# A change to a kernel

A Trainium2 kernel in raw Bass. Each change is traced through the code before it is run; then its result is given, and at the end why.

## The inputs

From the reference program:

~~~python
D_MODEL = 1024
BATCH = 1
SEQ = 512
DEPTH = 2
N_EVEN = (DEPTH + 1) // 2
N_ODD = DEPTH // 2
D_PLE = 256
EPS = 1e-6
CONV_GROUPS = 8
CONV_GROUP_DIM = 64
CONV_DIM = CONV_GROUPS * CONV_GROUP_DIM
CONV_WIDTH = 3
GMLP_HEADS = 8
GMLP_HEAD_DIM = 64
GMLP_DIM = GMLP_HEADS * GMLP_HEAD_DIM
GMLP_CHUNK = 128
EVEN_IN = 3 * CONV_DIM + 2 * GMLP_DIM
EVEN_MIX = CONV_DIM + GMLP_DIM
MLA_HEADS = 8
MLA_NOPE = 64
MLA_ROPE = 32
MLA_V = 64
MLA_QK = MLA_NOPE + MLA_ROPE
Q_LORA = 384
KV_LORA = 256
ROPE_THETA = 10000.0
ATTN_BLOCK = 128
MLSTM_HEADS = 4
MLSTM_QK = 64
MLSTM_V = 128
MLSTM_CHUNK = 64
ODD_IN = Q_LORA + KV_LORA + MLA_ROPE + 2 * MLSTM_HEADS * MLSTM_QK + 2 * MLSTM_HEADS * MLSTM_V + 2 * MLSTM_HEADS
ODD_MIX = MLA_HEADS * MLA_V + MLSTM_HEADS * MLSTM_V
D_FF = -(-8 * D_MODEL // (3 * 256)) * 256
DEPTH_2 = 1
GLA_HEADS = 4
GLA_DK_HEAD = 64
GLA_DV_HEAD = 128
GLA_DK = GLA_HEADS * GLA_DK_HEAD
GLA_DV = GLA_HEADS * GLA_DV_HEAD
GLA_GATE_RANK = 16
GLA_GATE_TAU = 16.0
def setup_inputs(seed=0):
    out = dict(first_inputs(seed))
    for name, value in second_inputs(seed + 1).items():
        if name != "x":
            out[name + "_2"] = value
    return out
def setup_inputs(seed=0):
    import zlib
    import numpy as np
    out = dict(_drawn_inputs(seed))
    spreads = {}
    factors = {'g_ple': 3.712,
     'ev_g_v': 3.423,
     'od_g_qa': 8.0,
     'od_g_kva': 7.628,
     'od_g_q': 8.0,
     'od_g_k': 8.0,
     'od_g_mh': 17.177,
     'gla_b_gate_2': 4.566,
     'gla_norm_2': 29.222,
     'swa_sinks_2': 64.0,
     'ffn_conv_b_2': 24.192,
     'norm_mix_pre_2': 3.241,
     'norm_mix_post_2': 6.798,
     'norm_ffn_pre_2': 4.791,
     'norm_ffn_post_2': 7.002,
     'gla_w_gate_up_2': 2.787,
     'pool_scale_2': 8.0,
     'w_branch_swa_2': 3.461}
    for name, (base, spread) in spreads.items():
        noise = np.random.default_rng([zlib.crc32(name.encode()), seed]).standard_normal(out[name].shape)
        drawn = base * np.exp(spread * noise) if base else spread * noise
        out[name] = __import__('jax').numpy.asarray(drawn.astype(out[name].dtype))
    for name, factor in factors.items():
        out[name] = (out[name] * factor).astype(out[name].dtype)
    return out
~~~

## The kernel

This version passes the check below. Parts that the changes do not touch are left out, as marked.

~~~python
from contextlib import ExitStack
import concourse.bass as bass
from concourse import mybir
F32 = mybir.dt.float32
F32R = mybir.dt.float32r
I32 = mybir.dt.int32
BF16 = mybir.dt.bfloat16
U32 = mybir.dt.uint32
ALU = mybir.AluOpType
ACT = mybir.ActivationFunctionType
AX_X = mybir.AxisListType.X
P = 128
T = 512
NT = T // P
# ... lines 15 to 20 left out
SLOTS = 4
LAST_ON_POOL = 5
SLOT = 9 * P
DOWN = (8, 7, 7)
BANKS = 4
# ... lines 26 to 29 left out
STAGES = [
# ... lines 31 to 36 left out
    ("norm_ple0", 0, 0, 2),
    ("norm_mix1", 0, 0, 2),
# ... lines 39 to 45 stand in the diff
    ("ple1", 10, 16, 0),
# ... lines 47 to 62 left out
COLS = {}
# ... lines 64 to 87 left out
        self.banks, self.full, self.done = banks, full, done
    def bank(self, n):
        return self.banks[n % BANKS]
    def wait_full(self, eng, n, more=0):
        eng.wait_ge(self.full[n % BANKS], more + n // BANKS + 1)
    def wait_done(self, eng, n, more=0):
        eng.wait_ge(self.done[n % BANKS], more + n // BANKS + 1)
    def wait_free(self, eng, n, more=0):
        if n >= BANKS:
            eng.wait_ge(self.done[n % BANKS], more + n // BANKS)
class Steps:
    def __init__(self, eng, sem):
        self.eng, self.sem, self.n = eng, sem, 0
    def did(self, ins):
        ins.then_inc(self.sem, 1)
        self.n = self.n + 1
    def settle(self):
        self.eng.wait_ge(self.sem, self.n)
# ... lines 106 to 108 left out
MLSTM_HEADS = 4
MLA_HEADS = 8
GLA_HEADS = 4
LEVELS = 8
# ... lines 113 to 118 stand in the diff
TWO_PI = 2 * PI
ROUND = 12582912.0
TURN_PARTS = (6.28125, 0.0019350051879882812, 3.0199159795074593e-07)
def ffn_units(up, down):
    order = [(part, 2 * j + b) for j in range(DC // 2) for part in range(len(DOWN)) for b in range(2)]
    return ([("out", up, i) for i in range(2 * FC)]
            + [("out" if part == len(DOWN) - 1 else "half", f"{down}_{part}", c) for part, c in order])
def fm(array, n, at=0):
    return [("out", array, at + i) for i in range(n)]
def tm(array, at=0):
# ... lines 129 to 164 left out
def swa_order():
    order = []
# ... lines 167 to 183 left out
TOKEN_ORDER = [("rows", 0)] + [("weights", h) for h in range(MLSTM_HEADS)] + [(part, a) for part in ("inter", "keys") for a in range(2)]
def beside_head(n):
    if n == 0:
        return [("scores", h) for h in range(MLSTM_HEADS)]
    if n == 1:
# ... lines 189 to 200 stand in the diff
    order = [("mo", 0)] + [("scores", part) for part in range(3)]
    for n in range(MLA_HEADS):
        if n + 1 < MLA_HEADS:
            order += [("scores", 3 * n + 3 + part) for part in range(3)]
        order += [("mo", c) for c, half in MO_HALVES.get(n, []) if half == 0]
    return order
def mla_order():
    order = [("q", 0), ("k", 0), ("q", 1), ("k", 1)]
# ... lines 209 to 218 stand in the diff
        def sb(name, shape, dt=F32):
            return ctx.enter_context(nc.sbuf_tensor("s_" + name, shape, dt))
        def sem(name):
            return ctx.enter_context(nc.semaphore(name))
# ... lines 223 to 226 left out
        ring = sb("ring", [P, SLOTS, SLOT])
        ring_low = nc.alloc_sbuf_tensor_at("s_ring_low", [P, SLOTS, SLOT], F32R, offset=ring_at)
        ring_high = sb("ring_high", [P, SLOTS, SLOT], F32R)
# ... lines 230 to 239 left out
        zero = sb("zero", [P, 1])
        ident = sb("ident", [P, P])
# ... lines 242 to 273 left out
        ple_p, at = region(A, DC, T)
        sums_ple, at = region(at, T)
# ... lines 276 to 278 left out
        ws, at = region(Y_END, 8, P)
        z_pad, at = region(at, 2, 2 + T)
        u_t, at = region(at, NT, 512)
        v_t, at = region(at, NT, 512)
        v_sq, at = region(at, 2, 512)
        mixed, at = region(at, NT, 512)
        g_v, at = region(at, 512)
        r2_row, at = region(at, T)
        b_col, at = region(at, 8)
        b_rows = arena[0:8, at:at + P]
        lat_q, at = halves_of("lat_q", Y_END, 3)
        lat_kv, LAT_END = halves_of("lat_kv", at, 2)
        k_t, _ = region(Y_END, NT, 768)
        qT, at = region(LAT_END - 4 * T, 2, T)
        kT, at = region(at, 2, T)
        mq, at = region(at, 2, T)
        mk, _ = region(at, 2, T)
        state, _ = region(at, 2, (NT - 1) * VX)
        state = state.rearrange("p a (c e) -> p a c e", c=NT - 1)
        mo, at = region(at + 2 * T, MLSTM_HEADS, T)
        pair_of = mo[0:4, 0, 0:2 * P].rearrange("p (a b) -> p a b", a=2)
        inter, at = region(at, 2, T)
# ... lines 301 to 304 left out
        prob, at = region(at, 2, 10 * P)
        probT, at = region(at, 10 * P)
        assert at <= 2 * DC * T + 2 * FC * T
        q_t, at = region(A, NT, 768)
        vx, at = region(at, NT, MLSTM_HEADS * VX)
        vx = vx.rearrange("p t (h e) -> p t h e", h=MLSTM_HEADS)
        wT, at = region(at, MLSTM_HEADS, T)
        kw, at = region(at, 2, (NT - 1) * P)
# ... lines 313 to 318 stand in the diff
        gk, at = region(at, 2, T)
        cum, at = region(at, 2, T)
        kd, at = region(at, 2, T)
        gv, at = region(at, NT, 512)
        pair, at = region(at, 2, 2, T)
        near, at = region(at, NT, 512)
        gr, at = region(at, NT, 512)
        far, at = region(at, GLA_HEADS, 768)
        qd, at = region(at, 2, T)
        pu, at = region(at, 4, 16 + T)
        sqT, at = region(at, 4, T)
        skT, at = region(at, 1, T)
        sv, at = region(at, NT, P)
        svT, at = region(at, T)
# ... lines 333 to 337 left out
        merged_sum, at = region(A, DC, T)
        sprobT, _ = region(at, 4, 2, T)
        branch1, at = halves_of("branch1", at, 4)
        branch0, at = halves_of("branch0", at, 4)
        sprob, at = region(at, 2, 2, T)
        osb, at = region(at, NT, T)
        pd, at = halves_of("pd", at - 8 * T, 4)
# ... lines 345 to 365 left out
        gains = sb("gains", [P, 6])
# ... lines 367 to 372 left out
        den = sb("den", [P, 32])
        rden = sb("rden", [P, 32])
        TW = {k: base["odd_tokens"][2] + i for i, k in enumerate(TOKEN_ORDER)}
        AG = {k: base["mla"][1] + i for i, k in enumerate(mla_outs())}
        AW = {k: base["mla"][2] + i for i, k in enumerate(mla_order())}
# ... lines 378 to 383 left out
        def row(name, at, n):
            at = at + ROWS[name] - ROWS["gla_norm" if name in ("gla_norm", "sinks") else "g_q"]
            return rows[:, at:at + n]
        stream = Turns([ctx.enter_context(nc.psum_tensor(f"stream_bank{i}", [P, 512], F32)) for i in range(BANKS)],
                       sems("stream_full", BANKS), sems("stream_done", BANKS))
        work = Turns([ctx.enter_context(nc.psum_tensor(f"work_bank{i}", [P, 512], F32)) for i in range(BANKS)],
                     sems("work_full", BANKS), sems("work_done", BANKS))
        slot_loaded = sems("slot_loaded", SLOTS)
# ... lines 392 to 414 left out
        hv_ready = sem("hv_ready")
# ... lines 416 to 420 left out
        rows_ready = sem("rows_ready")
# ... lines 422 to 427 stand in the diff
        logit_logged = sem("logit_logged")
# ... lines 429 to 449 left out
        gelu_ready = sem("gelu_ready")
# ... lines 451 to 456 stand in the diff
        y_high = sem("y_high")
# ... lines 458 to 494 left out
        freed, weights, loads, loaded = [], [], [0] * SLOTS, []
# ... lines 496 to 520 left out
        def pieces(u):
            array, i = weights[u]
            to = ring[:, u % SLOTS, :]
            if array == "w_even_u":
                w = a["w_even"].rearrange("f p (k c) -> p k f c", k=DC)
                return [(to[:, 512 * j:512 * j + 512].rearrange("p (f c) -> p f c", f=4), w[:, 2 * i + j, 12:16, :]) for j in range(2)]
            if array == "w_mo":
                return [(to[:, 256 * j:256 * j + 256].rearrange("p (k n) -> p k n", k=2),
                         a["w_odd"][13 + j].rearrange("p (k n) -> p k n", k=2)[:, :, i * P:(i + 1) * P]) for j in range(4)]
            if array == "w_small":
                return [(to[:, 0:320].rearrange("p (k n) -> p k n", k=DC), a["w_small"])]
            if array in PLE_GATE:
                return [(to[:, 0:D], a[PLE_GATE[array]][i][:, 0:D])]
            if array in PLE_PROJ:
                return [(to[:, 0:D].rearrange("p (c n) -> p c n", c=4), a[PLE_PROJ[array]].rearrange("c p n -> p c n")[:, 4 * i:4 * i + 4, D:D + 256])]
            if array == "w_gate":
                return [(to[:, 0:D], a["w_merge"][i][:, 0:D])]
            if array == "w_branch":
                return [(to[:, 0:512], a["w_merge"][i][:, D:D + 512])]
            if array in PIECES or array in DOWN_OF:
                whole, part = DOWN_OF[array]
                k, end = sum(DOWN[:part]), sum(DOWN[:part + 1])
                out, at = [], 0
                while k < end:
                    half, o = divmod(k, 11)
                    n = min(end, 11 * (half + 1)) - k
                    out.append((to[:, at * P:(at + n) * P], a[whole][2 * i + half][:, o * P:(o + n) * P]))
                    k, at = k + n, at + n
                return out
            return [(to[:, 0:a[array].shape[2]], a[array][i])]
        def wait_unit(eng, u, more=0):
            eng.wait_ge(split_ready[u % SLOTS], more + u // SLOTS + 1)
        block = ctx.enter_context(nc.Block())
        @block.sync
        def _(sp):
# ... lines 556 to 564 stand in the diff
                        with sp.Fori(1, 2 * FC // SLOTS) as r:
                            for j in range(SLOTS):
                                sp.wait_ge(stream.full[(g + j) % BANKS], r + (g + j) // BANKS)
                                sp.dma_start(ring[:, (u + j) % SLOTS, 0:D].unsqueeze(1),
                                             a[array][bass.ds(SLOTS * r + j, 1)].rearrange("a p n -> p a n")).then_inc(
                                    slot_loaded[(u + j) % SLOTS], 16)
                        u = u0 + 2 * FC
                        continue
                    if u >= SLOTS:
                        sp.wait_ge(*freed[u - SLOTS])
                    for to, src in pieces(u):
                        sp.dma_start(to, src).then_inc(slot_loaded[u % SLOTS], 16)
                    u += 1
            for c in (0, 1, 5, 2, 3, 6, 4, 7):
                sp.wait_ge(*((h_updated, DC + c + 1) if c < LAST_ON_POOL else (h_ended, c - LAST_ON_POOL + 1)))
                sp.dma_start(out[:, c, :], h[:, c, :]).then_inc(out_stored, 16)
            sp.wait_ge(turned_ready, 1)
            sp.wait_ge(out_stored, 16 * DC)
        @block.gpsimd
        def _(pool):
            def split(u, n, r=0):
                s = u % SLOTS
                pool.wait_ge(slot_loaded[s], 16 * r + loaded[u])
                hi = ring_high[:, s, 0:n]
                nc.gpsimd.tensor_tensor(hi, ring[:, s, 0:n], zero[:].to_broadcast([P, n]), ALU.add).then_inc(w_high, 1)
                pool.wait_ge(w_high, SLOTS * r + u + 1)
                nc.gpsimd.tensor_tensor(ring_low[:, s, 0:n], ring[:, s, 0:n], hi.bitcast(F32), ALU.subtract).then_inc(
                    split_ready[s], 1)
            def split_stage(name, skip=0):
                u0 = base[name][0]
# ... lines 595 to 606 left out
            nc.gpsimd.memset(zero[:], 0.0)
            steps.did(nc.gpsimd.memset(ident[:], 0.0))
            steps.did(nc.gpsimd.memset(ones[:], 1.0))
# ... lines 610 to 616 stand in the diff
                                              pattern=[[0, 8], [1, P]], channel_multiplier=-1))
            split_stage("even_in", skip=SLOTS)
# ... lines 619 to 658 left out
        def _(pe):
# ... lines 660 to 686 left out
            def feature_out(u, g, x, order=range(DC), wait_x=in_order, more=0):
# ... lines 688 to 696 left out
            def together(u, g, n, x, wait_x, order=range(DC), after={}):
                for i in range(n):
                    stream.wait_free(pe, g + i)
                for j, k in enumerate(order):
                    for i in range(n):
                        if j == 0:
                            wait_unit(pe, u + i)
                        wait_x(k)
                        mm = product(stream.bank(g + i)[:], weight(u + i, k * P), lambda p: x(k, p), j == 0, j == DC - 1)
                        if j == DC - 1:
                            mm.then_inc(stream.full[(g + i) % BANKS], 1)
# ... lines 708 to 715 stand in the diff
                            stream.wait_free(pe, g + t)
# ... lines 717 to 729 left out
            def y_in(k, p):
# ... lines 731 to 733 left out
            def even_in():
# ... lines 735 to 742 left out
                nc.tensor.transpose(work.bank(m)[:, 0:8], b_rows, ident[0:8, 0:8]).then_inc(work.full[m % BANKS], 1)
# ... lines 744 to 760 left out
            def even_out():
                u, g, _ = base["even_out"]
                order = [4, 5, 6, 7, 0, 1, 2, 3]
# ... lines 764 to 863 left out
            def token_weights(h):
# ... lines 865 to 867 left out
                nc.tensor.matmul(work.bank(m)[:].rearrange("p (c t) -> p c t", c=NT), ident_b[:],
                                 neg_before[:].unsqueeze(1).to_broadcast([P, NT, P]), start=False, stop=True).then_inc(work.full[m % BANKS], 1)
# ... lines 870 to 896 left out
            def head_scores(head):
                work.wait_done(pe, AW["q", head])
                work.wait_done(pe, AW["k", head])
                for part, (lo, tiles) in enumerate(PROB_PARTS):
                    g = AG["scores", 3 * head + part]
                    stream.wait_free(pe, g)
                    for i in tiles:
                        at = PROB_AT[i] - lo
                        nc.tensor.matmul(stream.bank(g)[:, at:at + (i + 1) * P], qT[0:96, head % 2, i * P:(i + 1) * P],
                                         kT[0:96, head % 2, 0:(i + 1) * P], start=True, stop=True, skip_group_check=True)
                        mm = nc.tensor.matmul(stream.bank(g)[:, at + i * P:at + (i + 1) * P], ident_b[:], neg_after[:], start=False,
# ... lines 908 to 930 stand in the diff
                    work.wait_free(pe, AW["scores", 2 * a + e])
                for c in range(NT):
                    for e in range(2):
                        m = AW["scores", 2 * a + e]
                        half = slice(64 * e, 64 * e + 64)
                        mm = nc.tensor.matmul(work.bank(m)[:, c * P:(c + 1) * P], mk[half, a, c * P:(c + 1) * P],
# ... lines 937 to 952 left out
            def chunk_hidden(c):
# ... lines 954 to 956 left out
                for a in range(2):
                    if c:
                        work.wait_done(pe, AW["state", 2 * c - 2 + a])
                    for e, m in enumerate(banks):
                        head = 2 * a + e
                        work.wait_done(pe, AW["scores", head])
# ... lines 963 to 966 left out
                    for e, m in enumerate(banks if c else []):
                        half = slice(64 * e, 64 * e + 64)
# ... lines 969 to 972 left out
            def turn_chunk(name, n, src):
                m = AW[name, n]
                work.wait_free(pe, m)
# ... lines 976 to 991 stand in the diff
                u, g, _ = base["mla_up"]
# ... lines 993 to 1006 left out
            def mla():
# ... lines 1008 to 1012 left out
                for n in range(MLA_HEADS):
                    if n + 1 < MLA_HEADS:
# ... lines 1015 to 1022 stand in the diff
                    if n == 1:
                        for c in range(NT - 1):
                            for a in range(2):
                                chunk_state(c, a)
# ... lines 1027 to 1048 stand in the diff
                token_outs(u, g, hn_wait("norm_mix2"), {1: lambda: norm_sum("norm_mix2"), 3: lambda: factor_row("norm_mix2")})
                features(u + 4, g + 4, 3)
# ... lines 1051 to 1056 left out
            def gla():
# ... lines 1058 to 1061 left out
                for n in range(LEVELS):
                    if n:
                        pe.wait_ge(pair_ready, n)
                    for half in range(2):
                        for r in range(2):
                            work.wait_free(pe, GW["level", n, 2 * half + r])
                        for o in range(4):
                            for r in range(2):
                                m = GW["level", n, 2 * half + r]
                                i, c = 2 * half + o // 2, o % 2
                                cut = (slice(64 * r, 64 * r + 64), c, slice(i * P, (i + 1) * P))
# ... lines 1073 to 1276 left out
        def _(scalar):
# ... lines 1278 to 1326 left out
            def even_in():
# ... lines 1328 to 1349 left out
                for t in range(NT):
                    for head in range(8):
                        cut = slice(head * 64, head * 64 + 64)
# ... lines 1353 to 1411 left out
            def odd_in():
                g, m = base["odd_in"][1:]
                for c in range(5):
# ... lines 1415 to 1417 left out
                    to = lat_sums[:, c // 3, :] if c in (0, 3) else work.bank(m + c % 2)[:]
# ... lines 1419 to 1429 left out
            def odd_tokens():
# ... lines 1431 to 1439 left out
                nc.scalar.activation(exp_m[:], row_cols[:, 16:32], ACT.Exp, scale=-1.0).then_inc(exp_m_ready, 1)
# ... lines 1441 to 1447 left out
                for t in range(NT):
                    stream.wait_full(scalar, g + t)
                    nc.scalar.activation(vx[:, t, :, 0:P], stream.bank(g + t)[:].rearrange("p (h e) -> p h e", h=MLSTM_HEADS), ACT.Copy,
                                         scale=rs_col[:, t:t + 1]).then_inc(stream.done[(g + t) % BANKS], 1)
# ... lines 1452 to 1459 left out
            def head_turn(head):
                m = AW["q", head]
                work.wait_full(scalar, m)
                nc.scalar.activation(qT[0:96, head % 2, :], work.bank(m)[0:96, :], ACT.Copy, scale=gains[0:96, 0:1]).then_inc(
                    work.done[m % BANKS], 1)
            def head_scores(head):
                scalar.wait_ge(m_ready, head + 1)
# ... lines 1467 to 1474 stand in the diff
                                                 ACT.Exp, scale=q_rstd[:, head, i:i + 1], bias=neg_m[:, c:c + 1],
                                                 accum_out=den[:, c:c + 1])
                    x.then_inc(stream.done[n % BANKS], 1)
            def mla_up():
# ... lines 1479 to 1481 left out
                for n in range(16):
# ... lines 1483 to 1485 left out
                    if kv:
# ... lines 1487 to 1490 left out
                        nc.scalar.activation(heads(qk_sq[:, t, half * 256:half * 256 + 256]), heads(o[:])[:, :, 0:64],
                                             ACT.Square, scale=rs).then_inc(squared, 1)
                        x = nc.scalar.activation(heads(v_m[:, t, half * 256:half * 256 + 256]), heads(o[:])[:, :, 64:128],
                                                 ACT.Copy, scale=rs)
                    else:
                        nc.scalar.activation(qk_sq[:, t, half * 384:half * 384 + 384], o[:, 0:384], ACT.Square, scale=rs).then_inc(squared, 1)
# ... lines 1497 to 1512 stand in the diff
            def mla():
# ... lines 1514 to 1517 left out
                for n in range(MLA_HEADS):
                    if n + 1 < MLA_HEADS:
                        head_scores(n + 1)
                    if n + 2 < MLA_HEADS:
                        head_turn(n + 2)
# ... lines 1523 to 1545 stand in the diff
                for t in range(NT):
                    stream.wait_full(scalar, g + t)
                    nc.scalar.activation(gv[:, t, :], stream.bank(g + t)[:], ACT.Copy, scale=rs_col[:, t:t + 1]).then_inc(
# ... lines 1549 to 1563 left out
            def decays(n):
                scalar.wait_ge(exponent_ready, n)
                nc.scalar.activation(pair[:, n % 2], pair[:, n % 2], ACT.Exp, scale=1.0 / 16).then_inc(decay_ready, 1)
            def take_r():
                for t in range(NT):
                    n = base["gla_in"][1] + 9 + t
                    stream.wait_full(scalar, n)
                    nc.scalar.activation(gr[:, t, :], stream.bank(n)[:], ACT.Copy, scale=rs_col[:, t:t + 1]).then_inc(
# ... lines 1572 to 1707 left out
        def _(dve):
            steps = Steps(dve, dve_steps)
            calls = [0]
            def rsqrt(n, to=rstd, bank=None):
                calls[0] += 1
                dve.wait_ge(rs_guessed, calls[0])
                x = nc.vector.tensor_tensor(rt[:, 0, 0:n], rs0[:, 0:n], rs0[:, 0:n], ALU.mult)
                if bank is None:
                    steps.did(x)
                    steps.settle()
                else:
                    x.then_inc(work.done[bank % BANKS], 1)
                    work.wait_done(dve, bank)
                steps.did(nc.vector.scalar_tensor_tensor(rt[:, 1, 0:n], rt[:, 0, 0:n], -0.5, ms[:, 0:n], ALU.mult, ALU.mult))
                steps.settle()
                nc.vector.scalar_tensor_tensor(to[:, 0:n], rt[:, 1, 0:n], 1.5, rs0[:, 0:n], ALU.add, ALU.mult).then_inc(rstd_ready, 1)
# ... lines 1724 to 1999 left out
            def hv_sums(t):
                dve.wait_ge(hv_squared, t + 1)
                steps.did(nc.vector.tensor_reduce(stat[:, 4 * t:4 * t + 4], hv_sq[:, t, :].rearrange("p (a b) -> p a b", a=4),
                                                  AX_X, ALU.add))
                if t == NT - 1:
                    steps.settle()
                    nc.vector.tensor_scalar(ms[:, 0:16], stat[:, 0:16], 1.0 / P, EPS, ALU.mult, ALU.add).then_inc(ms_ready, 1)
# ... lines 2007 to 2057 left out
            def head_turn(head):
# ... lines 2059 to 2063 left out
                nc.vector.tensor_scalar(kT[0:64, head % 2, :], work.bank(m)[0:64, :], gains[0:64, 1:2], None, ALU.mult).then_inc(
                    work.done[m % BANKS], 1)
            def head_scores(head):
                for part, (lo, tiles) in enumerate(PROB_PARTS):
                    n = AG["scores", 3 * head + part]
                    stream.wait_full(dve, n)
                    for i in tiles:
                        at, c = PROB_AT[i] - lo, NT * head + i
                        steps.did(nc.vector.tensor_reduce(neg_m[:, c:c + 1], stream.bank(n)[:, at:at + (i + 1) * P], AX_X, ALU.max, negate=True))
                steps.settle()
# ... lines 2074 to 2091 stand in the diff
                nc.vector.tensor_tensor(wT[:, h, :], work.bank(m)[:], wT[:, h, :], ALU.mult).then_inc(work.done[m % BANKS], 1)
            def inter_queries():
                for a in range(2):
                    work.wait_done(dve, TW["inter", a])
                    nc.vector.tensor_tensor(mq[:, a, P:T], mq[:, a, P:T], inter[:, a, P:T], ALU.mult).then_inc(qi_ready, 1)
            def take_state(c, a):
# ... lines 2098 to 2101 left out
                else:
                    work.wait_done(dve, AW["state", 2 * c - 2 + a])
# ... lines 2104 to 2107 left out
            def take_hidden(c):
# ... lines 2109 to 2120 left out
                steps.did(nc.vector.reciprocal(r, d))
                steps.settle()
                for e in range(2):
                    m = AW["hidden", 2 * c + e]
                    nc.vector.tensor_tensor(hv[:, c, :].rearrange("p (a e v) -> p a e v", a=2, e=2)[:, :, e, :],
# ... lines 2126 to 2141 stand in the diff
                nc.vector.tensor_tensor(mo[:, c, :], stream.bank(n)[:], rstd_row[:], ALU.mult).then_inc(stream.done[n % BANKS], 1)
            def gate_hidden(h):
                m = AW["hy", h]
                work.wait_full(dve, m)
                dve.wait_ge(mo_ready, h + 1)
                nc.vector.scalar_tensor_tensor(work.bank(m)[:], mo[:, h, :], 1.0, work.bank(m)[:], ALU.add, ALU.mult).then_inc(hy_made, 1)
            def mla():
                head_turn(0)
                head_turn(1)
# ... lines 2151 to 2162 stand in the diff
                        inter_queries()
                    if n == 1:
# ... lines 2165 to 2195 stand in the diff
                e4 = pair[:, n % 2].rearrange("p c (n two s) -> p (c n) two s", two=2, s=s)
                left, right = c4[:, :, 0, :], c4[:, :, 1, :]
                mid = c4[:, :, 0, s - 1:s].to_broadcast([P, T // s, s])
                steps.did(nc.vector.tensor_tensor(e4[:, :, 0, :], mid, left, ALU.subtract))
                nc.vector.tensor_tensor(e4[:, :, 1, :], right, mid, ALU.subtract).then_inc(exponent_ready, 1)
            def pairs_of(n):
                s = 1 << (n - 1)
                cut = lambda x, half: x.rearrange("p c (n two s) -> p (c n) two s", two=2, s=s)[:, :, half, :]
# ... lines 2204 to 2206 left out
                nc.vector.tensor_tensor(cut(e, 1), cut(e, 1), cut(gq, 1), ALU.mult).then_inc(pair_ready, 1)
# ... lines 2208 to 2224 left out
            def gla():
# ... lines 2226 to 2297 left out
                for t in range(NT):
                    for head in range(GLA_HEADS):
                        cut = slice(head * P, (head + 1) * P)
# ... lines 2301 to 2522 left out
    at = np.cumsum([0, 384, 256, 32, 256, 256, 512, 512, 8])
    q_lat, kv_lat, k_pe, mq, mk, mv, mo, gates = (w[:, x:y] for x, y in zip(at[:-1], at[1:]))
# ... lines 2525 to 2531 left out
    at = np.cumsum([0, 256, 256, 512, 16, 512, 512, 128, 128, 512, 3072])
# ... lines 2533 to 2561 left out
~~~

## The check

Each version is built for the chip and then run in the instruction-level simulator with its race detector on. The run must end, and the outputs must be finite and agree with the reference within bounds. A version can fail by a data race, a semaphore race, a deadlock, NaN or inf, wrong values, a read of memory that it has not written, or a refusal by the build. The simulator fills memory that was never written with NaN and refuses most reads of bytes that still belong to an earlier tile. The race detector takes semaphore waits and drains, with what follows from them, as order. Queue order serves between TensorE's matmuls and transposes, except in the row-tile case below; on another engine it does not order a compute instruction's write after an earlier compute instruction's read, whatever the distance. It also counts as data races, when nothing orders them, two engines on one PSUM bank and 32-partition quadrant, reads included; two matmuls from different row tiles of one tiling mode into one bank and quadrant; and two Pool instructions in which different Q7 cores both read or both write the same 16 partitions, the cores being counted from each operand's start partition. A wait on an engine's compute instruction covers its earlier compute instructions. Most reads of SBUF or PSUM bytes last written under another tensor's name are refused, padding included.

## Change 1, to the kernel above

~~~diff
--- before.py
+++ after.py
@@ -39,7 +39,7 @@
     ("odd_in", 10, 10, 4),
     ("mla_up", 4, 16, 1),
     ("odd_tokens", 4, 4, 9),
-    ("mla", 4, 28, 74),
+    ("mla", 4, 28, 70),
     ("odd_out", 8, 8, 0),
     ("norm_ffn1", 0, 0, 2),
     ("ffn1", FFN_UNITS, FFN_OUTS, 0),
@@ -113,6 +113,8 @@
 SWA_STEPS = 8
 PROB_AT = {0: 0, 2: P, 1: 4 * P, 3: 6 * P}
 PROB_PARTS = ((0, (0, 2)), (4 * P, (1,)), (6 * P, (3,)))
+KEY_PARTS = (((0, 0), (0, 1), (0, 2), (0, 3)), ((1, 1), (1, 2), (1, 3), (3, 3)), ((2, 2), (2, 3)))
+PAIR_AT = {2: 0, 4: 1, 6: 2}
 VX = P + 1
 QK_RSQRTS = 100
 PI = 3.141592653589793
@@ -189,12 +191,8 @@
         return [("state", 2 * c + a) for c in range(NT - 1) for a in range(2)]
     if n in (2, 3):
         return [("hidden", 2 * c + e) for c in range(2 * n - 4, 2 * n - 2) for e in range(2)]
-    if n == 6:
-        return [("hy", h) for h in range(MLSTM_HEADS)]
-    if n == 7:
-        return [("y", j) for j in range(3)]
     return []
-MO_HALVES = {0: [(1, 0)], 1: [(1, 1)], 2: [(2, 0), (2, 1)], 3: [(3, 0)], 4: [(3, 1)]}
+MO_HALVES = {0: [(1, 0)], 1: [(1, 1)], 2: [(2, 0)], 3: [(2, 1)], 4: [(3, 0)], 5: [(3, 1)]}
 def mo_ended(n):
     return [c for c, half in MO_HALVES.get(n, []) if half]
 def mla_outs():
@@ -209,10 +207,10 @@
     for n in range(MLA_HEADS):
         if n + 2 < MLA_HEADS:
             order += [("q", n + 2), ("k", n + 2)]
-        if n:
-            order.append(("out", n - 1))
+        if n in PAIR_AT:
+            order += [("row", PAIR_AT[n]), ("pair", PAIR_AT[n])]
         order += beside_head(n) + [("turned", 3 * n + part) for part in range(3)]
-    return order + [("out", MLA_HEADS - 1), ("y", 3)]
+    return order + [("hy", h) for h in range(MLSTM_HEADS)] + [("row", 3), ("pair", 3)]
 def build(nc, a, out):
     base, n_units = stage_bases()
     with ExitStack() as ctx:
@@ -313,6 +311,20 @@
         assert at <= Y_END
         hv, hv_sq = gate_rows, wT
         v_m = tmp
+        pair_rows = (inter, mq)
+        def pair_row(j):
+            return pair_rows[j // 2][:, j % 2, :]
+        def prob_keys(head, key):
+            if head % 2:
+                return (k_t[:, 0:2, 0:256], k_t[:, 0:3, 256:384], k_t[:, 2:4, 0:128], k_t[:, 3, 256:384])[key]
+            lo, n = ((0, 4), (4, 3), (8, 2), (7, 1))[key]
+            return probT[:, lo * P:(lo + n) * P]
+        def prob_part(head, part):
+            if head % 2:
+                return (k_t[:, 0:2, 0:256], k_t[:, 0:4, 256:384], k_t[:, 2:4, 0:128])[part]
+            return (probT[:, 0:4 * P], probT[:, 4 * P:8 * P], probT[:, 8 * P:10 * P])[part]
+        def shaped(v, like):
+            return v if len(like.shape) == 2 else v.rearrange("p (a b) -> p a b", a=like.shape[1])
         def lat(c, p):
             return lat_q[:, p, c, :] if c < 3 else lat_kv[:, p, c - 3, :]
         gq, at = region(A, 2, T)
@@ -422,6 +434,9 @@
         qi_ready = sem("qi_ready")
         mo_ready = sem("mo_ready")
         hy_made = sem("hy_made")
+        rden_ready = sem("rden_ready")
+        pair_made = sem("pair_made")
+        y_low_made = sem("y_low_made")
         angle_ready = sem("angle_ready")
         turned_ready = sem("turned_ready")
         freq_ready = sem("freq_ready")
@@ -451,6 +466,8 @@
         act_ready = sem("act_ready")
         split_ready = sems("split_ready", SLOTS)
         w_high = sem("w_high")
+        first_high = sem("first_high")
+        first_half = sem("first_half")
         sums_made = sem("sums_made")
         act_high = sem("act_high")
         h_gated = sem("h_gated")
@@ -556,9 +573,11 @@
             for q in range(X_PARTS):
                 cut = slice(q * DC // X_PARTS, (q + 1) * DC // X_PARTS)
                 sp.dma_start(h[:, cut, :], a["x"][:, cut, :]).then_inc(x_loaded[q], 16)
+                for to, src in pieces(q):
+                    sp.dma_start(to, src).then_inc(slot_loaded[q], 16)
             for name, units, _, _ in STAGES:
                 u0, g, _ = base[name]
-                u = u0
+                u = max(u0, SLOTS)
                 while u < u0 + units:
                     if u - u0 == SLOTS and FFN_UNITS == units:
                         array = weights[u][0]
@@ -610,7 +629,15 @@
             steps.settle()
             steps.did(nc.gpsimd.affine_select(out=ident[:], in_=ident[:], compare_op=ALU.not_equal, fill=1.0, base=0,
                                               pattern=[[-1, P]], channel_multiplier=1))
-            for u in range(SLOTS):
+            pool.wait_ge(slot_loaded[0], loaded[0])
+            for half in range(2):
+                cut = slice(512 * half, 512 * half + 512)
+                hi = ring_high[:, 0, cut]
+                nc.gpsimd.tensor_tensor(hi, ring[:, 0, cut], zero[:].to_broadcast([P, 512]), ALU.add).then_inc(*((w_high, 1) if half else (first_high, 1)))
+                pool.wait_ge(*((w_high, 1) if half else (first_high, 1)))
+                nc.gpsimd.tensor_tensor(ring_low[:, 0, cut], ring[:, 0, cut], hi.bitcast(F32), ALU.subtract).then_inc(
+                    *((split_ready[0], 1) if half else (first_half, 1)))
+            for u in range(1, SLOTS):
                 split(u, D)
             pool.wait_ge(tables_loaded, 16 * N_TABLES)
             steps.did(nc.gpsimd.affine_select(out=ws, in_=ws, compare_op=ALU.is_ge, fill=0.0, base=0,
@@ -708,8 +735,11 @@
                     if j in after:
                         after[j]()
             def token_part(u, g, i, wait_x=in_order, between=None):
-                wait_unit(pe, u + i)
                 for k in range(2):
+                    if u + i == 0 and k == 0:
+                        pe.wait_ge(first_half, 1)
+                    else:
+                        wait_unit(pe, u + i)
                     wait_x(2 * i + k)
                     for t in range(NT):
                         if i == 0 and k == 0:
@@ -908,23 +938,36 @@
                                               stop=True, skip_group_check=True)
                     mm.then_inc(stream.full[g % BANKS], 1)
             def head_turned(head):
-                for part, (lo, tiles) in enumerate(PROB_PARTS):
+                for part in range(3):
+                    stream.wait_done(pe, AG["scores", 3 * head + part])
+                for part, blocks in enumerate(KEY_PARTS):
                     m = AW["turned", 3 * head + part]
                     work.wait_free(pe, m)
-                    stream.wait_done(pe, AG["scores", 3 * head + part])
-                    for j in range(sum(tiles) + len(tiles)):
-                        mm = nc.tensor.transpose(work.bank(m)[:, j * P:(j + 1) * P], prob[:, head % 2, lo + j * P:lo + (j + 1) * P], ident[:])
+                    for o, (key, i) in enumerate(blocks):
+                        at = PROB_AT[i] + key * P
+                        mm = nc.tensor.transpose(work.bank(m)[:, o * P:(o + 1) * P], prob[:, head % 2, at:at + P], ident[:])
                     mm.then_inc(work.full[m % BANKS], 1)
-            def head_out(head):
-                m = AW["out", head]
+            def pair_out(j):
+                m = AW["row", j]
                 work.wait_free(pe, m)
-                for part in range(3):
-                    work.wait_done(pe, AW["turned", 3 * head + part])
+                pe.wait_ge(rden_ready, j + 1)
                 for i in range(NT):
-                    for j in range(i + 1):
-                        at = PROB_AT[i] + j * P
-                        mm = nc.tensor.matmul(work.bank(m)[:, i * 64:i * 64 + 64], probT[:, at:at + P],
-                                              v_m[:, j, head * 64:head * 64 + 64], start=(j == 0), stop=(j == i))
+                    for e in range(2):
+                        c = NT * (2 * j + e) + i
+                        mm = nc.tensor.matmul(work.bank(m)[64 * e:64 * e + 64, i * P:(i + 1) * P], rden[:, c:c + 1].to_broadcast([P, 64]),
+                                              ident[:], start=True, stop=True)
+                mm.then_inc(work.full[m % BANKS], 1)
+                m = AW["pair", j]
+                work.wait_free(pe, m)
+                for head in (2 * j, 2 * j + 1):
+                    for part in range(3):
+                        work.wait_done(pe, AW["turned", 3 * head + part])
+                for key in range(NT):
+                    for e in range(2):
+                        head = 2 * j + e
+                        x = prob_keys(head, key)
+                        mm = nc.tensor.matmul(shaped(work.bank(m)[64 * e:64 * e + 64, key * P:T], x), v_m[:, key, head * 64:head * 64 + 64], x,
+                                              start=(key == 0), stop=(key == NT - 1))
                 mm.then_inc(work.full[m % BANKS], 1)
             def chunk_scores(a):
                 for e in range(2):
@@ -976,16 +1019,6 @@
                 for t in range(NT):
                     mm = nc.tensor.transpose(work.bank(m)[:, t * P:(t + 1) * P], src[:, t, n * P:(n + 1) * P], ident[:])
                 mm.then_inc(work.full[m % BANKS], 1)
-            def turn_out(j):
-                m = AW["y", j]
-                work.wait_free(pe, m)
-                for e in range(2):
-                    head = 2 * j + e
-                    work.wait_done(pe, AW["out", head])
-                    for t in range(NT):
-                        mm = nc.tensor.matmul(work.bank(m)[64 * e:64 * e + 64, t * P:(t + 1) * P], k_t[:, t, head * 96:head * 96 + 64], ident[:],
-                                              start=True, stop=True)
-                mm.then_inc(work.full[m % BANKS], 1)
             def mo_half(c, half):
                 half_out(base["mla"][0] + c, AG["mo", c], (half,))
             def mla_up():
@@ -1015,8 +1048,8 @@
                         head_scores(n + 1)
                     if n + 2 < MLA_HEADS:
                         head_turn(n + 2)
-                    if n:
-                        head_out(n - 1)
+                    if n in PAIR_AT:
+                        pair_out(PAIR_AT[n])
                     if n == 0:
                         chunk_scores(0)
                         chunk_scores(1)
@@ -1027,22 +1060,21 @@
                     if n in (2, 3):
                         for c in range(2 * n - 4, 2 * n - 2):
                             chunk_hidden(c)
-                    if n == 6:
-                        pe.wait_ge(hv_ready, NT)
-                        for h in range(MLSTM_HEADS):
-                            turn_chunk("hy", h, hv)
-                    if n == 7:
-                        for j in range(3):
-                            turn_out(j)
                     for c, half in MO_HALVES.get(n, []):
                         mo_half(c, half)
                     head_turned(n)
+                pe.wait_ge(hv_ready, NT)
+                for h in range(MLSTM_HEADS):
+                    turn_chunk("hy", h, hv)
             def odd_out():
                 u, g, _ = base["odd_out"]
                 def wait_y(k):
-                    work.wait_done(pe, AW["hy", k - 4] if k >= 4 else AW["y", k])
-                order = [4, 5, 6, 7, 0, 1, 2, 3]
-                together(u, g, 2, y_in, wait_y, order, {1: lambda: head_out(MLA_HEADS - 1), 3: lambda: turn_out(3)})
+                    if k < 2:
+                        pe.wait_ge(y_low_made, k + 1)
+                    else:
+                        work.wait_done(pe, AW["hy", k - 4] if k >= 4 else AW["pair", k])
+                order = [0, 1, 2, 4, 5, 6, 7, 3]
+                together(u, g, 2, y_in, wait_y, order, {2: lambda: pair_out(3)})
                 features(u + 2, g + 2, 6, y_in, order)
             def gla_in():
                 u, g, m = base["gla_in"]
@@ -1467,8 +1499,8 @@
                 for part, (lo, tiles) in enumerate(PROB_PARTS):
                     n = AG["scores", 3 * head + part]
                     stream.wait_full(scalar, n)
-                    if head >= 2:
-                        work.wait_full(scalar, AW["turned", 3 * (head - 2) + part])
+                    if head >= 2 and part == 0:
+                        work.wait_full(scalar, AW["turned", 3 * (head - 2) + 2])
                     for i in tiles:
                         at, c = PROB_AT[i], NT * head + i
                         x = nc.scalar.activation(prob[:, head % 2, at:at + (i + 1) * P], stream.bank(n)[:, at - lo:at - lo + (i + 1) * P],
@@ -1497,16 +1529,26 @@
                         x = nc.scalar.activation(q_t[:, t, half * 384:half * 384 + 384], o[:, 0:384], ACT.Copy, scale=rs)
                     x.then_inc(stream.done[(g + n) % BANKS], 1)
             def take_turned(head):
-                part, (lo, tiles) = 2, PROB_PARTS[2]
-                m = AW["turned", 3 * head + part]
+                m = AW["turned", 3 * head]
                 work.wait_full(scalar, m)
-                nc.scalar.activation(probT[:, lo:lo + 4 * P], work.bank(m)[:], ACT.Copy).then_inc(work.done[m % BANKS], 1)
-            def y_halves(name, n, to, **scale):
-                m = AW[name, n]
+                to = prob_part(head, 0)
+                nc.scalar.activation(to, shaped(work.bank(m)[:], to), ACT.Copy).then_inc(work.done[m % BANKS], 1)
+            def take_row_of(j):
+                m = AW["row", j]
                 work.wait_full(scalar, m)
-                if name == "hy":
-                    scalar.wait_ge(hy_made, n + 1)
-                nc.scalar.activation(y[:, 0, to, :], work.bank(m)[:], ACT.Copy, **scale).then_inc(y_high, 1)
+                if j == 0:
+                    for a in range(2):
+                        work.wait_done(scalar, AW["state", 2 * (NT - 2) + a])
+                nc.scalar.activation(pair_row(j), work.bank(m)[:], ACT.Copy).then_inc(work.done[m % BANKS], 1)
+            def pair_high(j):
+                if j < 2:
+                    work.wait_done(scalar, AW["pair", j])
+                else:
+                    scalar.wait_ge(pair_made, j - 1)
+                nc.scalar.activation(y[:, 0, j, :], pair_row(j) if j < 2 else work.bank(AW["pair", j])[:], ACT.Copy).then_inc(y_high, 1)
+            def hy_high(h):
+                scalar.wait_ge(hy_made, h + 1)
+                nc.scalar.activation(y[:, 0, 4 + h, :], work.bank(AW["hy", h])[:], ACT.Copy, scale=gains[:, 2 + h:3 + h]).then_inc(y_high, 1)
             def mo_gate(c):
                 stream.wait_done(scalar, AG["mo", c])
                 nc.scalar.activation(mo[:, c, :], mo[:, c, :], ACT.Tanh, scale=0.5).then_inc(mo_ready, 1)
@@ -1523,23 +1565,28 @@
                     if n == 0:
                         mo_gate(0)
                     for c in mo_ended(n - 1):
-                        mo_gate(c)
+                        if n < 6:
+                            mo_gate(c)
+                    if n in PAIR_AT:
+                        take_row_of(PAIR_AT[n])
                     if n == 4:
                         for t in range(NT):
                             for e in range(2):
                                 work.wait_done(scalar, AW["hidden", 2 * t + e])
                             nc.scalar.activation(hv_sq[:, t, :], hv[:, t, :], ACT.Square).then_inc(hv_squared, 1)
+                    take_turned(n)
                     if n == 5:
+                        mo_gate(3)
                         scalar.preload_act_table_set(LNEXP)
                         rsqrt_guess(16)
                     if n == 6:
-                        for h in range(MLSTM_HEADS):
-                            y_halves("hy", h, 4 + h, scale=gains[:, 2 + h:3 + h])
-                    if n == 7:
-                        for j in range(3):
-                            y_halves("y", j, j)
-                    take_turned(n)
-                y_halves("y", 3, 3)
+                        pair_high(0)
+                        pair_high(1)
+                pair_high(2)
+                for h in range(MLSTM_HEADS):
+                    hy_high(h)
+                take_row_of(3)
+                pair_high(3)
             def gla_in():
                 g, m = base["gla_in"][1:]
                 scalar.wait_ge(rstd_ready, RSQRTS["norm_mix2"])
@@ -2074,18 +2121,21 @@
                 cut = slice(NT * head, NT * head + NT)
                 nc.vector.tensor_tensor(neg_m[:, cut], neg_m[:, cut], q_rstd[:, head, :], ALU.mult).then_inc(m_ready, 1)
             def take_turned(head):
-                for part, (lo, tiles) in enumerate(PROB_PARTS[0:2]):
-                    m, w = AW["turned", 3 * head + part], (sum(tiles) + len(tiles)) * P
+                for part in (1, 2):
+                    m, to = AW["turned", 3 * head + part], prob_part(head, part)
                     work.wait_full(dve, m)
-                    nc.vector.tensor_copy(probT[:, lo:lo + w], work.bank(m)[:, 0:w]).then_inc(work.done[m % BANKS], 1)
-            def take_out(head):
-                m, cut = AW["out", head], slice(NT * head, NT * head + NT)
-                stream.wait_done(dve, AG["scores", 3 * head + 2])
-                steps.did(nc.vector.reciprocal(rden[:, cut], den[:, cut]))
+                    nc.vector.tensor_copy(to, shaped(work.bank(m)[:, 0:len(KEY_PARTS[part]) * P], to)).then_inc(work.done[m % BANKS], 1)
+            def pair_shares(j):
+                cut = slice(2 * NT * j, 2 * NT * j + 2 * NT)
+                for part in range(3):
+                    stream.wait_done(dve, AG["scores", 3 * (2 * j + 1) + part])
+                nc.vector.reciprocal(rden[:, cut], den[:, cut]).then_inc(rden_ready, 1)
+            def take_pair(j):
+                m = AW["pair", j]
+                work.wait_done(dve, AW["row", j])
                 work.wait_full(dve, m)
-                steps.settle()
-                nc.vector.tensor_tensor(k_t[:, :, head * 96:head * 96 + 64], work.bank(m)[:, 0:256].rearrange("p (t e) -> p t e", t=NT),
-                                        rden[:, cut].unsqueeze(2).to_broadcast([P, NT, 64]), ALU.mult).then_inc(work.done[m % BANKS], 1)
+                x = nc.vector.tensor_tensor(pair_row(j) if j < 2 else work.bank(m)[:], work.bank(m)[:], pair_row(j), ALU.mult)
+                x.then_inc(*((work.done[m % BANKS], 1) if j < 2 else (pair_made, 1)))
             def take_scores(h):
                 m = AW["scores", h]
                 work.wait_full(dve, m)
@@ -2126,16 +2176,19 @@
                                             work.bank(m)[:, 0:2 * VX].rearrange("p (a v) -> p a v", a=2)[:, :, 0:P],
                                             mrden[:, 4 * c + e:4 * c + 4:2].unsqueeze(2).to_broadcast([P, 2, P]),
                                             ALU.mult).then_inc(work.done[m % BANKS], 1)
-            def y_low(name, n, to):
-                m = AW[name, n]
-                order = [("hy", h) for h in range(MLSTM_HEADS)] + [("y", j) for j in range(4)]
-                dve.wait_ge(y_high, 8 + order.index((name, n)) + 1)
-                if name == "hy":
-                    x = nc.vector.scalar_tensor_tensor(y[:, 1, to, :], work.bank(m)[:], gains[:, 2 + n:3 + n], y[:, 0, to, :].bitcast(F32),
-                                                       ALU.mult, ALU.subtract)
+            def pair_low(j):
+                dve.wait_ge(y_high, 8 + j + 1 + (MLSTM_HEADS if j == 3 else 0))
+                if j < 2:
+                    nc.vector.tensor_tensor(y[:, 1, j, :], pair_row(j), y[:, 0, j, :].bitcast(F32), ALU.subtract).then_inc(y_low_made, 1)
                 else:
-                    x = nc.vector.tensor_tensor(y[:, 1, to, :], work.bank(m)[:], y[:, 0, to, :].bitcast(F32), ALU.subtract)
-                x.then_inc(work.done[m % BANKS], 1)
+                    m = AW["pair", j]
+                    nc.vector.tensor_tensor(y[:, 1, j, :], work.bank(m)[:], y[:, 0, j, :].bitcast(F32), ALU.subtract).then_inc(
+                        work.done[m % BANKS], 1)
+            def hy_low(h):
+                m = AW["hy", h]
+                dve.wait_ge(y_high, 8 + 3 + h + 1)
+                nc.vector.scalar_tensor_tensor(y[:, 1, 4 + h, :], work.bank(m)[:], gains[:, 2 + h:3 + h], y[:, 0, 4 + h, :].bitcast(F32),
+                                               ALU.mult, ALU.subtract).then_inc(work.done[m % BANKS], 1)
             def take_mo(c):
                 n = AG["mo", c]
                 stream.wait_full(dve, n)
@@ -2151,12 +2204,12 @@
                 head_scores(0)
                 take_mo(0)
                 for n in range(MLA_HEADS):
+                    if n in PAIR_AT:
+                        pair_shares(PAIR_AT[n])
                     if n + 1 < MLA_HEADS:
                         head_scores(n + 1)
                     if n + 2 < MLA_HEADS:
                         head_turn(n + 2)
-                    if n:
-                        take_out(n - 1)
                     if n == 0:
                         for h in range(MLSTM_HEADS):
                             take_scores(h)
@@ -2165,31 +2218,35 @@
                         for c in range(NT - 1):
                             for a in range(2):
                                 take_state(c, a)
+                    if n == 6:
+                        rsqrt(16)
+                    if n in PAIR_AT:
+                        take_pair(PAIR_AT[n])
                     if n in (2, 3):
                         for c in range(2 * n - 4, 2 * n - 2):
                             take_hidden(c)
-                    if n == 5:
-                        rsqrt(16)
+                    if n == 4:
+                        for t in range(NT):
+                            hv_sums(t)
+                    if n == 7:
+                        pair_shares(3)
+                    for c in mo_ended(n):
+                        take_mo(c)
+                    take_turned(n)
+                    if n == 6:
                         dve.wait_ge(rstd_ready, calls[0])
                         for t in range(NT):
                             hv_scale(t)
-                    if n == 6:
-                        for h in range(MLSTM_HEADS + 1):
-                            if h < MLSTM_HEADS:
-                                gate_hidden(h)
-                            if h:
-                                y_low("hy", h - 1, 3 + h)
-                    if n == 7:
-                        for j in range(3):
-                            y_low("y", j, j)
-                    for c in mo_ended(n):
-                        take_mo(c)
-                    take_turned(n)
-                    if n == 4:
-                        for t in range(NT):
-                            hv_sums(t)
-                take_out(MLA_HEADS - 1)
-                y_low("y", 3, 3)
+                for j in range(2):
+                    pair_low(j)
+                gate_hidden(0)
+                pair_low(2)
+                for h in range(MLSTM_HEADS):
+                    if h + 1 < MLSTM_HEADS:
+                        gate_hidden(h + 1)
+                    hy_low(h)
+                take_pair(3)
+                pair_low(3)
             def exponents(n):
                 s = 1 << (n - 1)
                 c4 = cum.rearrange("p c (n two s) -> p (c n) two s", two=2, s=s)
~~~

### Trace

1. Hunks in order.
 - STAGES: mla work turns go from 74 to 70.
 - Constants: KEY_PARTS and PAIR_AT are added.
 - Orders: "hy" moves to the end, and "out"/"y" become "row"/"pair". MO_HALVES is respaced.
 - Views: pair_row over inter and mq; prob_keys and prob_part over probT and k_t.
 - Semaphores: rden_ready, pair_made, y_low_made, first_high, first_half.
 - SP: the first weight loads are interleaved with x. Pool: unit 0 is split in halves. PE: token_part waits for half a unit.
 - PE: head_turned regroups blocks by key, pair_out replaces head_out and turn_out, and odd_out's order changes.
 - ACT: take_turned takes part 0; take_row_of, pair_high and hy_high are new.
 - DVE: take_turned takes parts 1 and 2; pair_shares, take_pair, pair_low and hy_low are new, and the mla loop is reordered.

2. Does 70 match the list? q/k 16, turned 24, row/pair 8, scores 4, state 6, hidden 8, hy 4 sum to 70. It matches.

3. Numbering from the stage's first turn:
 - Prelude q,k,q,k take 0-3.
 - n=0: q,k 4,5; scores 6-9; turned 10-12.
 - n=1: 13,14; state 15-20; turned 21-23.
 - n=2: 24,25; row0 26, pair0 27; hidden 28-31; turned 32-34.
 - n=3: 35,36; hidden 37-40; turned 41-43.
 - n=4: 44,45; row1 46, pair1 47; turned 48-50.
 - n=5: 51,52; turned 53-55.
 - n=6: row2 56, pair2 57; turned 58-60.
 - n=7: turned 61-63. Then hy 64-67, row3 68, pair3 69.
 PE's printed calls follow this order. The stage base shifts every number alike, so differences of 4 stay in one bank.

4. Startup. Does the half split count correctly? Half 0 signals first_high and first_half; half 1 signals w_high and split_ready[0]. So w_high is 1 before `split(1, D)`, which waits for 2. token_part waits for first_half at k=0 and for the unit at k=1, matching columns 0:512 and 512:1024 of D. X_PARTS is left out, so whether four units are issued in SP's loop cannot be seen; the stage loop's `max(u0, SLOTS)` fits four.

5. Shapes. Key 0 of an odd head uses `k_t[:, 0:2, 0:256]`, 512 columns, and writes key*P:T = 0:512. Key 1 is 3*128 into 128:512, key 2 is 2*128 into 256:512, key 3 is 128 into 384:512. For even heads probT blocks 0-3, 4-6, 8-9 and 7 are the same blocks. Part 1 puts (3,3) fourth: probT block 7, or k_t row 3 columns 256:384. Widths agree, each output stays within one 2 KiB bank, and start at key 0 spans all 512 columns.

6. Do odd heads overwrite live keys in k_t? They touch columns 0:384, heads 0-3 at 96 each. The first such write follows turned(1). PE issues head_turn(3) before it, and matmuls complete in program order on TensorE, so full on turned(1) covers the transposes of head 3. At n=2, pair_out(0) precedes head_turned(2), and head 3's writes wait for an even later full. Both buffers are thus read before refill.

7. inter as the rows' home: DVE reads inter in inter_queries, at n=0 or n=1, before take_state. ACT's take_row_of(0) waits for done of the last two states, later DVE instructions, so that read is ordered. mq for row 2 is read by chunk_hidden at n=2,3; full on row2 at n=6 comes after those matmuls.

8. Early pair turns, first trip. Turn 30 (hidden) needs row0 at 26 released: take_row_of(0) increments done on its copy. Turn 31 needs pair0 at 27: take_pair(0) waits for row0 done and pair0 full, writes pair_row(0), and increments `work.done`. At n=4, turn 51 needs turn 47, and take_pair(1) releases it the same way. Neither release waits on a later PE turn.

9. Last in-loop trip, j=2. Who releases turn 57? take_pair(2) ends with `x.then_inc(*((work.done[m % BANKS], 1) if j < 2 else (pair_made, 1)))`, so it raises only pair_made. pair_high(2) raises only y_high. The sole increment of done for turn 57 is in pair_low(2), the else branch: `.then_inc(work.done[m % BANKS], 1)`.

10. Who needs that release? The next turn in the bank is 57+4 = 61, which is turned(7, part 0). head_turned(7) calls `work.wait_free(pe, m)` first. With a base b, the wait is done[(b+61)%4] >= (b+61)//4 = (b+57)//4 + 1, exactly the count after turn 57 is done. Turns 53, 49 and earlier give one less.

11. Does DVE reach pair_low(2) without PE? In DVE's mla, pair_low(2) stands after the loop. At n=7 DVE runs `take_turned(7)`, which executes `work.wait_full(dve, m)` for turns 62 and 63. PE issues those only after turn 61, inside the same head_turned loop. So DVE waits for PE while PE waits for DVE.

12. Can ACT break it? At n=7 ACT runs take_turned(7), waiting for full of turn 61. `pair_high(2)` comes after the loop, and pair_low(2) needs y_high >= 8+2+1 = 11, which includes it. That is a second closed loop through ACT. Could a stray increment lift the count? The n=6 `rsqrt(16)` has bank None and uses steps; the other printed releases are one per turn. No printed line supplies the missing count.

13. Remaining places. Row2 at 56 is released by ACT, so turn 60 passes. Turns 58 and 59 follow 54 and 55, taken by DVE at n=5. After the loop, pair3 and hy are not reached. rden as stationary with a broadcast step is an fp32 [128,64] operand from partition 0; its output column tiles start at 0 and 64. The reciprocal waits for all score parts of the odd head, which ACT finishes after the even head's, so den is complete.

14. Weighing: no earlier race or refusal appears in the printed lines. The cycle is independent of schedule: PE at turned(7,0) waits for pair_low(2); DVE waits for turned(7,1) first; ACT waits for turned(7,0) before pair_high(2). The run is expected to stop in the mla stage at head 7.

Verdict before the run: it deadlocks (chance of passing: 3 in 100).

### Result

The version deadlocked.

~~~text
DeadlockException: Deadlock detected!
simulate(): machine quiescent with 49 timeline(s) still parked — deadlock:
  core 0 I-10506: parked on SemWait { wait: SyncWait { sync_type: semaphore, id: 108, ant_name: Some("work_full0"), wait_mode: sem_ge_imm, wait_value: Some(24), wait_reg: None }, receive_overhead_ns: 8 }
  core 0 I-12216: parked on SemWait { wait: SyncWait { sync_type: semaphore, id: 109, ant_name: Some("work_full1"), wait_mode: sem_ge_imm, wait_value: Some(24), wait_reg: None }, receive_overhead_ns: 7 }
[cut]
~~~

## Trying a fix

Steps 9 to 12 found this fault. `work_full0` at 24 and `work_full1` at 24 mean turns 92 and 93, likely steps 11 and 12's ACT and DVE waits for turns 61 and 62. PE's wait is cut. Pair 2 must be released before `take_turned(7)` on both engines.

~~~diff
--- before.py
+++ after.py
@@ -1583,5 +1583,5 @@
                         pair_high(0)
                         pair_high(1)
-                pair_high(2)
+                        pair_high(2)
                 for h in range(MLSTM_HEADS):
                     hy_high(h)
@@ -2231,4 +2231,5 @@
                     if n == 7:
                         pair_shares(3)
+                        pair_low(2)
                     for c in mo_ended(n):
                         take_mo(c)
@@ -2241,5 +2242,4 @@
                     pair_low(j)
                 gate_hidden(0)
-                pair_low(2)
                 for h in range(MLSTM_HEADS):
                     if h + 1 < MLSTM_HEADS:
~~~

`take_pair(2)` precedes DVE's `take_turned(6)`, so ACT can run `pair_high(2)` at n = 6 and raise `y_high` to 11. DVE's `pair_low(2)` then frees turn 57 before either engine waits for head 7. The order of `y_high` increments is unchanged. The risk is the earlier write of `y`, whose storage likely overlaps `q_t`, `vx` and `wT`; their reads precede pair 2 or `take_pair(2)`. A race hidden behind the deadlock in `odd_out` remains possible. Chance of passing: 77 in 100.

The patched version passed the check.

The run confirms that turn 57 is now released in time and that no hidden fault stops the check; the patched version was not run on a chip. The patch cures the cycle and gives up deferring pair 2's split past head 7. One sentence before the run is too strict: ACT may already be waiting in `take_turned(7)` when DVE's `pair_low(2)` frees turn 57. That is harmless, because ACT has by then run `pair_high(2)`, and only DVE's own wait for head 7 has to come after the release. Another way to release turn 57 in time is to let `take_pair(2)` put its product in `pair_row(2)` and raise the bank's done itself, as it does for `j < 2`, with `pair_high(2)` and `pair_low(2)` then reading `pair_row(2)`. The overlap of `y` with `q_t`, `vx` and `wT` was inferred from left-out lines.

## Why change 1 failed

The rule comes from the code: `wait_free` lets turn n start only after the done of turn n-4, so no engine on the way to that done may first wait for turn n or for a turn that PE issues later. In the original kernel, `y_low("y", j, j)` ran before `take_turned(7)` and gave its banks back inside n=7. A chip would hang too, since the same semaphore cycle is in the program.

The trace in hindsight. The forecast was right. Steps 9 to 12 decided it. Recounted, the 70 turns, 57+4=61 and the `y_high` count of 11 hold.

One detail in step 8 is off: it places turn 51 at n=4, but by step 3 turn 51 is the first turn of n=5. Its dependence on turn 47, and the release by `take_pair(1)`, are right, so the forecast is not affected.

Step 4 left the count of units issued at start open, since X_PARTS is not printed. The patched version keeps the halved first split, the key regrouping in `k_t` and `probT`, and the broadcast `rden` operand unchanged, and it passed; that settles these for the check. The two printed parks name no engine, but their semaphores and values fit the ACT and DVE waits of steps 11 and 12, with a stage base of 31 inferred. No second fault showed.

To carry over. When results start staying in a rotating PSUM bank until a later read, find the line that raises that turn's done and check that its engine reaches it before waiting on the bank's next turn or on anything issued after it. Check the engines that it waits for in the same way. Do this for every index of a branch such as `j < 2`, since one pair may sit inside the loop and its release outside.
